# A change to a kernel

A Trainium2 kernel in raw Bass for eight cores. Each change is traced through the code before it is run; then its result is given, and at the end why.

## The inputs

From the reference program:

~~~python
D_MODEL = 1024
BATCH = 8
SEQ = 2048
DEPTH = 1
DEC_BATCH = 128
DEC_SEQ = 4
PAST_LEN = 16384
D_MIX = D_MODEL
D_CONV = D_MIX // 2
D_POOL = D_MIX - D_CONV
POOL_WINDOWS = (2, 4, 8, 16)
N_POOL_GROUPS = len(POOL_WINDOWS)
POOL_GC = D_POOL // N_POOL_GROUPS
POOL_MAX = max(POOL_WINDOWS)
CONV_W = 3
D_IN = 4 * D_CONV + 2 * D_POOL
EPS = 1e-6
def setup_inputs(seed: int = 0) -> dict:
    key = jax.random.key(seed)
    ks = jax.random.split(key, 12)
    f32 = jnp.float32
    x_prompt = jax.random.normal(ks[0], (BATCH, SEQ, D_MODEL), f32)
    x_sample = jax.random.normal(ks[1], (DEC_BATCH, DEC_SEQ, D_MODEL), f32)
    state_conv = jax.random.normal(ks[2], (DEPTH, DEC_BATCH, CONV_W - 1, D_CONV), f32)
    state_pool = jax.random.normal(ks[3], (DEPTH, DEC_BATCH, POOL_MAX - 1, D_POOL), f32)
    norm_g = 1.0 + 0.02 * jax.random.normal(ks[4], (DEPTH, D_MODEL), f32)
    w_in = jax.random.normal(ks[5], (DEPTH, D_MODEL, D_IN), f32) * D_MODEL ** -0.5
    conv_w = jax.random.normal(ks[6], (DEPTH, CONV_W, D_CONV), f32) * CONV_W ** -0.5
    pool_w = jax.random.normal(ks[7], (DEPTH, N_POOL_GROUPS, POOL_GC, POOL_GC), f32) * POOL_GC ** -0.5
    pool_scale = 1.0 + 0.02 * jax.random.normal(ks[8], (DEPTH, D_POOL), f32)
    w_out = jax.random.normal(ks[9], (DEPTH, D_MIX, D_MODEL), f32) * D_MIX ** -0.5
    final_g = 1.0 + 0.02 * jax.random.normal(ks[10], (D_MODEL,), f32)
    return {"x_prompt": x_prompt, "x_sample": x_sample,
            "state_conv": state_conv, "state_pool": state_pool,
            "norm_g": norm_g, "w_in": w_in, "conv_w": conv_w, "pool_w": pool_w,
            "pool_scale": pool_scale, "w_out": w_out, "final_g": final_g}
~~~

## The kernel

This version passes the check below. Parts that the changes do not touch are left out, as marked.

~~~python
import contextlib
import numpy as np
import concourse.bass as bass
import concourse.mybir as mybir
from concourse.bass_utils import run_bass_kernel_spmd
F32 = mybir.dt.float32
BF16 = mybir.dt.bfloat16
AF = mybir.ActivationFunctionType
ALU = mybir.AluOpType
N_CORES = 8
D = 1024
NKC = 8
SEQ = 2048
NS = 16
TPOS = 4
EPS = 1e-6
COL_B, COL_C, COL_U, COL_ZA, COL_V, COL_ZB = 0, 512, 1024, 1536, 2048, 2560
COLS = {"b": COL_B, "c": COL_C, "u": COL_U, "za": COL_ZA, "v": COL_V, "zb": COL_ZB}
WINDOWS = (2, 4, 8, 16)
GS_DOWN = (3, 2, 1, 0)
S = 4
NXS = 8
NH = 3
W_PIECES = [[(COL_V + 128 * g, 128)] for g in GS_DOWN] + [[(COL_ZB, 512)]] + [
# ... lines 25 to 38 left out
W_TABLE, W_RNG, W_TOT = _w_in_layout()
class Count:
    def __init__(self, sem, keys):
        self.sem = sem
        self.keys = list(keys)
        self.number = {k: i + 1 for i, k in enumerate(self.keys)}
        self.raised = 0
    def n(self, key):
        return self.number[key]
    def up(self, key):
        assert self.keys[self.raised] == key, (self.keys[self.raised], key)
        self.raised += 1
        return self.sem
class Steps:
    def __init__(self, sem):
        self.sem = sem
        self.n = 0
    def up(self):
        self.n += 1
        return self.sem
class Engine:
    def __init__(self, e):
        self.e = e
        self.seen = {}
    def wait_ge(self, sem, value):
        if self.seen.get(sem.name, 0) < value:
            self.seen[sem.name] = value
            self.e.wait_ge(sem, value)
def build_program():
    nc = bass.Bass("TRN2", target_bir_lowering=False)
    def din(name, shape):
        return nc.dram_tensor(name, list(shape), F32, kind="ExternalInput")
    def dout(name, shape):
        return nc.dram_tensor(name, list(shape), F32, kind="ExternalOutput")
    xp = din("xp", [SEQ, D]).ap()
    xs_d = din("xs", [NS * TPOS, D]).ap()
    sc_d = din("sc", [2 * NS, 512]).ap()
    sp_d = din("sp", [15 * NS, 512]).ap()
    ng_d = din("ng", [128, D]).ap()
    win_d = din("w_in", [128, W_TOT]).ap()
    cw_d = din("cw", [128, 12]).ap()
    pw_d = din("pw", [4, 128, 128]).ap().rearrange("g c d -> c g d")
    psc_d = din("psc", [128, 4]).ap()
    wout_d = din("w_out", [128, NKC * D]).ap()
    fg_d = din("fg", [128, D]).ap()
    yp = dout("yp", [SEQ, D]).ap()
    ys_d = dout("ys", [NS * TPOS, D]).ap()
    ncp_d = dout("ncp", [2, 512]).ap()
# ... lines 87 to 89 left out
    with contextlib.ExitStack() as es:
        def sb(name, shape, dt=F32):
            return es.enter_context(nc.sbuf_tensor(name, list(shape), dt))
        def ps(name, shape, dt=F32):
            return es.enter_context(nc.psum_tensor(name, list(shape), dt))
        def sem(name):
            return es.enter_context(nc.semaphore(name))
        w_in = sb("w_in_bf", [128, W_TOT], BF16)
        w_out = sb("w_out_bf", [128, 2, NKC, 512], BF16)
        pw = sb("pw_bf", [128, 4, 128], BF16)
        gb = sb("gb", [128, D])
        fgb = sb("fgb", [128, D])
        cw = sb("cw_sb", [128, 12])
        psc = sb("psc_sb", [128, 4])
        ident_bf = sb("ident_bf", [128, 128], BF16)
        ident_f = sb("ident_f", [128, 128])
        invcnt = sb("invcnt", [128, 16])
        neghalf = sb("neghalf", [128, 1])
        tmpfix = sb("tmpfix", [128, 16])
        xt = [sb(f"xt{i}", [128, D]) for i in range(NXS)]
        xt_s = sb("xt_s", [128, D])
        xsb = [sb(f"xsb{i}", [128, D], BF16) for i in range(2)]
        hT = [sb(f"hT{i}", [128, NKC, 512], BF16) for i in range(2)]
        hT_s = sb("hT_s", [128, NKC, 64], BF16)
        NSUB = 17
        ssx = sb("ssx", [128, NSUB])
        rx = sb("rx", [128, NSUB])
# ... lines 117 to 135 left out
        pT = ps("pT", [128, 1024], BF16)
        pP = [ps(f"pP{i}", [128, 512]) for i in range(4)]
        pW = ps("pW", [128, 512])
        pO = [ps("pO0", [128, 512]), ps("pO1", [128, 512])]
        pT3 = pT[:].rearrange("p (k t) -> p k t", k=NKC)
        pO0b3 = pO[0].bitcast(BF16)[:].rearrange("p (k t) -> p k t", k=NKC)
        def rows(gs):
            return 64 if gs == 16 else 128
        def xtile(gs):
            return xt_s if gs == 16 else xt[gs % NXS]
        def ntok(b):
            return 64 if b == S else 512
        def unit(b):
            return 16 if b == S else 1
        def hT_of(b):
            return hT_s if b == S else hT[b % 2]
        def mix_of(b):
            return mix_s if b == S else mix
        def pooled_of(b, g):
            return pooledS[g] if b == S else pooled[g]
        def cu(b, j, lo, hi):
            return cu_ext_s[:, j, lo:hi] if b == S else cu_ext[j][:, lo:hi]
        def vx(b, g, lo, hi):
            return v_ext_s[:, g, lo:hi] if b == S else v_ext[g][:, lo:hi]
        def v_new(b, g):
            return vx(b, g, 15 * unit(b), 15 * unit(b) + ntok(b))
        def cu_new(b, j):
            return cu(b, j, 2 * unit(b), 2 * unit(b) + ntok(b))
        def sbz_of(b, g):
            return sbz_s[:, g, :] if b == S else sbz[g][:, :]
        def sa_of(b, j):
            return sa_s[:, :] if b == S else sa[j % 2][:, :]
        def A_of(b, j):
            return Ab_s[:, :] if b == S else Ab[j % 2][:, :]
        GROUP = {0: (0, S), 1: (1,), 2: (2,), 3: (3,)}
        CHUNKS = []
# ... lines 172 to 176 left out
        PLACE = {c: i for i, c in enumerate(CHUNKS)}
        SUBS = [0, 1, 2, 3, 16] + list(range(4, 16))
        OUTS = [0, 1, 16, 2, 3] + list(range(4, 16))
        BG = [(x, g) for b in range(4) for x in GROUP[b] for g in GS_DOWN]
        BJ = [(x, j) for b in range(4) for j in range(4) for x in GROUP[b]]
        PB = [(b, g) for b in range(4) for g in GS_DOWN]
        PJ = [(b, j) for b in range(4) for j in range(4)]
        SQ = ["warm"] + [("x", gs) for gs in SUBS[:5]] + [("x", gs) for gs in range(4, 8)]
        SQ += [("h", gs) for gs in OUTS[:5]]
        SQ += [("x", gs) for gs in range(8, 12)] + [("h", gs) for gs in range(4, 8)]
        SQ += [("x", gs) for gs in range(12, 16)] + [("h", gs) for gs in range(8, 16)]
        pe_tr = Count(sem("pe_tr"), SUBS)
        pe_ch = Count(sem("pe_ch"), CHUNKS)
        pe_pw = Count(sem("pe_pw"), PB[:4] + [(S, "all")] + PB[4:])
        pe_out = Count(sem("pe_out"), [(gs, h) for gs in OUTS for h in range(2)])
        pe_st = Count(sem("pe_st"), [0, 1, 2, 3, 4, "cs", "vs0", "vs1", "vp", "cp"])
        a_sq = Count(sem("a_sq"), SQ)
        a_ev = Count(sem("a_ev"), [gs for gs in SUBS if gs not in (1, 3)])
        a_ch = Count(sem("a_ch"), [c for c in CHUNKS if c[1] in ("v", "zb", "u", "za")])
        a_t1 = Count(sem("a_t1"), BJ)
        a_st = Count(sem("a_st"), [0, 1, 2, 3, 4, "cs", "vs0", "vs1", "vp", "cp"])
        d_init = Count(sem("d_init"), ["halo"])
        d_xs = Count(sem("d_xs"), [0, 1, 2, 3, 16] + list(range(8, 16)))
        d_ev = Count(sem("d_ev"), [1, 3])
        d_ch = Count(sem("d_ch"), [c for c in CHUNKS if c[1] in ("c", "b")])
        d_pl = Count(sem("d_pl"), BG)
        d_vr = Count(sem("d_vr"), PB[:12])
# ... lines 204 to 206 left out
        d_th = Count(sem("d_th"), [(gs, h) for gs in OUTS for h in range(2)])
        d_ty = Count(sem("d_ty"), OUTS)
        d_own = Steps(sem("d_own"))
        p_id = Count(sem("p_id"), ["neghalf", "bf", "f"])
        p_rx = Count(sem("p_rx"), SUBS)
        p_xs = Count(sem("p_xs"), range(4, 8))
        p_sum = Count(sem("p_sum"), BG)
# ... lines 214 to 217 left out
        m_g = sem("m_g")
        m_const = sem("m_const")
# ... lines 220 to 222 left out
        m_w = [sem(f"m_w{k}") for k in range(len(W_PIECES))]
        m_wo = [sem(f"m_wo{h}") for h in range(2)]
        m_y = [sem(f"m_y{i}") for i in range(NH)]
        def evac(chunk):
            return a_ch if chunk[1] in ("v", "zb", "u", "za") else d_ch
        def x_landed(gs):
            return (m_xs, 16) if gs == 16 else (m_x[gs % NXS], 16 * (gs // NXS + 1))
        def hslot(gs):
            return OUTS.index(gs) % NH
        def stores_of_slot(gs):
            return OUTS.index(gs) // NH
        block = es.enter_context(nc.Block())
        @block.tensor
        def _(t):
            pe = Engine(t)
            def transposes(gs, q, alt=False):
                m = rows(gs)
                bank = pO0b3 if alt else pT3
                if gs in (4, 5, 6, 7):
                    pe.wait_ge(p_xs.sem, p_xs.n(gs))
                else:
                    pe.wait_ge(d_xs.sem, d_xs.n(gs))
                pe.wait_ge(p_id.sem, p_id.n("bf"))
                if alt and gs == 3:
                    pe.wait_ge(d_ev.sem, d_ev.n(1))
                if not alt and a_ev.n(gs) > 1:
                    pe.wait_ge(a_ev.sem, a_ev.n(gs) - 1)
                for kc in range(NKC):
                    ins = t.transpose(out=bank[:, kc, 0:m], in_=xsb[q][0:m, kc * 128:(kc + 1) * 128],
                                      identity=ident_bf[0:m, 0:m])
                ins.then_inc(pe_tr.up(gs), 1)
            def project(b, kind, i):
                c = (b, kind, i)
                place = PLACE[c]
                n = ntok(b)
                bank = pP[place % 4]
                if place >= 4:
                    was = CHUNKS[place - 4]
                    pe.wait_ge(evac(was).sem, evac(was).n(was))
                piece, off, width = W_TABLE[COLS[kind] + 128 * i]
                pe.wait_ge(m_w[piece], 16)
                if kind == "v":
                    for gs in ([16] if b == S else range(4 * b, 4 * b + 4)):
                        if gs in (1, 3):
                            pe.wait_ge(d_ev.sem, d_ev.n(gs))
                        else:
                            pe.wait_ge(a_ev.sem, a_ev.n(gs))
                for kc in range(NKC):
                    ins = t.matmul(bank[:, 0:n], lhsT=w_in[:, off + kc * width:off + kc * width + 128],
                                   rhs=hT_of(b)[:, kc, 0:n], start=(kc == 0), stop=(kc == NKC - 1))
                ins.then_inc(pe_ch.up(c), 1)
            def state_in(i):
                bank = pO[(i + 1) % 2]
                pe.wait_ge(m_stin, 48)
                pe.wait_ge(p_id.sem, p_id.n("f"))
                if i == 1:
                    pe.wait_ge(d_ev.sem, d_ev.n(3))
                if i >= 2:
                    pe.wait_ge(a_st.sem, a_st.n(i - 2))
                if i < 4:
                    t.transpose(out=bank[:, 0:128], in_=hsb[0][:, i * 128:(i + 1) * 128], identity=ident_f[:, :])
                    t.transpose(out=bank[:, 128:240], in_=hsb[0][0:112, 512 + i * 128:512 + (i + 1) * 128],
                                identity=ident_f[0:112, 0:112]).then_inc(pe_st.up(i), 1)
                else:
                    for j in range(4):
                        ins = t.transpose(out=bank[:, j * 32:(j + 1) * 32], in_=hsb[1][0:32, j * 128:(j + 1) * 128],
                                          identity=ident_f[0:32, 0:32])
                    ins.then_inc(pe_st.up(i), 1)
            def pool_map(b, g):
                pe.wait_ge(d_pl.sem, d_pl.n((b, g)))
                pe.wait_ge(m_pw, 16)
                if (b, g) != (0, 3):
                    before = (S, 0) if (b, g) == (1, 3) else PB[PB.index((b, g)) - 1]
                    pe.wait_ge(d_yb.sem, d_yb.n(before))
                t.matmul(pW[:, :], lhsT=pw[:, g, :], rhs=pooled[g][:, :], start=True,
                         stop=True).then_inc(pe_pw.up((b, g)), 1)
            def pool_map_sample():
                pe.wait_ge(d_pl.sem, d_pl.n((S, 0)))
                pe.wait_ge(d_yb.sem, d_yb.n((0, 0)))
                for g in GS_DOWN:
                    ins = t.matmul(pW[:, g * 64:(g + 1) * 64], lhsT=pw[:, g, :], rhs=pooledS[g][:, :], start=True,
                                   stop=True)
                ins.then_inc(pe_pw.up((S, "all")), 1)
# ... lines 306 to 330 left out
            def state_out_sample(part):
# ... lines 332 to 343 left out
                else:
                    pe.wait_ge(a_st.sem, a_st.n("cs"))
                    for g in range(4):
                        ins = t.transpose(out=pP[2][0:112, g * 128:(g + 1) * 128], in_=v_ext_s[:, g, 192:304],
                                          identity=ident_f[:, :])
                    ins.then_inc(pe_st.up("vs1"), 1)
            def state_out_prompt():
                for g in range(4):
                    ins = t.transpose(out=pP[0][0:15, g * 128:(g + 1) * 128], in_=v_ext[g][:, 512:527],
                                      identity=ident_f[:, :])
                ins.then_inc(pe_st.up("vp"), 1)
                for j in range(4):
                    ins = t.transpose(out=pP[1][0:2, j * 128:(j + 1) * 128], in_=cu_ext[j][:, 512:514],
                                      identity=ident_f[:, :])
                ins.then_inc(pe_st.up("cp"), 1)
            for gs in range(4):
                transposes(gs, gs % 2, alt=(gs % 2 == 1))
            for g in GS_DOWN:
                project(0, "v", g)
                if g == 3:
# ... lines 364 to 405 left out
        def _(t):
            act = Engine(t)
            def square(kind, gs):
                m = rows(gs)
                if kind == "x":
                    act.wait_ge(*x_landed(gs))
                else:
                    act.wait_ge(d_th.sem, d_th.n((gs, 1)))
                act.wait_ge(a_sq.sem, a_sq.n((kind, gs)) - 1)
                src = xtile(gs) if kind == "x" else hsb[hslot(gs)]
                dst = ssx if kind == "x" else ssh
                t.activation(out=junk[0:m, :], in_=src[0:m, :], func=AF.Square,
                             accum_out=dst[0:m, gs:gs + 1]).then_inc(a_sq.up((kind, gs)), 1)
            def evacuate(gs):
                m = rows(gs)
                act.wait_ge(pe_tr.sem, pe_tr.n(gs))
                c0 = 0 if gs == 16 else (gs % 4) * 128
                dst = hT_of(S if gs == 16 else gs // 4)
                t.activation(out=dst[:, :, c0:c0 + m], in_=pT3[:, :, 0:m],
                             func=AF.Copy).then_inc(a_ev.up(gs), 1)
            def bank_of(c):
                return pP[PLACE[c] % 4][:, 0:ntok(c[0])]
            def take_v(b, g):
                c = (b, "v", g)
                act.wait_ge(pe_ch.sem, pe_ch.n(c))
                if b == 0:
                    act.wait_ge(d_init.sem, d_init.n("halo"))
                elif b != S:
                    act.wait_ge(d_vr.sem, d_vr.n((b - 1, g)))
                t.activation(out=v_new(b, g), in_=bank_of(c), func=AF.Copy).then_inc(a_ch.up(c), 1)
            def take_zb(b, g):
                c = (b, "zb", g)
                act.wait_ge(pe_ch.sem, pe_ch.n(c))
                if b not in (0, S):
                    act.wait_ge(d_yb.sem, d_yb.n((b - 1, g)))
                t.activation(out=sbz_of(b, g), in_=bank_of(c), func=AF.Silu).then_inc(a_ch.up(c), 1)
            def take_u(b, j):
                c = (b, "u", j)
                act.wait_ge(pe_ch.sem, pe_ch.n(c))
                if b == 0:
                    act.wait_ge(d_init.sem, d_init.n("halo"))
                elif b != S:
                    act.wait_ge(d_cr.sem, d_cr.n((b - 1, j)))
                t.activation(out=cu_new(b, j), in_=bank_of(c), func=AF.Copy).then_inc(a_ch.up(c), 1)
            def sa_A_free(b, j):
                if b == S:
                    return (S, j - 1) if j > 0 else None
                if j >= 2:
                    return (b, j - 2)
                return (b - 1, j + 2) if b > 0 else None
            def take_za(b, j):
                c = (b, "za", j)
                act.wait_ge(pe_ch.sem, pe_ch.n(c))
                if sa_A_free(b, j):
                    act.wait_ge(d_ya.sem, d_ya.n(sa_A_free(b, j)))
                t.activation(out=sa_of(b, j), in_=bank_of(c), func=AF.Silu).then_inc(a_ch.up(c), 1)
            def first_tap(b, j):
                act.wait_ge(d_ch.sem, d_ch.n((b, "c", j)))
                act.wait_ge(m_const, 48)
                if b == S:
                    act.wait_ge(a_st.sem, a_st.n(4))
                if sa_A_free(b, j):
                    act.wait_ge(d_ya.sem, d_ya.n(sa_A_free(b, j)))
                t.activation(out=A_of(b, j), in_=cu(b, j, 0, ntok(b)), func=AF.Copy,
                             scale=cw[:, 3 * j:3 * j + 1]).then_inc(a_t1.up((b, j)), 1)
            def state_in(i):
                bank = pO[(i + 1) % 2]
                act.wait_ge(pe_st.sem, pe_st.n(i))
                if i < 4:
                    t.activation(out=v_ext_s[:, i, 0:240], in_=bank[:, 0:240],
                                 func=AF.Copy).then_inc(a_st.up(i), 1)
                else:
                    t.activation(out=cu_ext_s[:, :, 0:32], in_=bank[:, 0:128].rearrange("p (j c) -> p j c", j=4),
                                 func=AF.Copy).then_inc(a_st.up(i), 1)
            def state_out(key, dst, src, gs):
                act.wait_ge(pe_st.sem, pe_st.n(key))
                act.wait_ge(d_th.sem, d_th.n((gs, 1)))
                t.activation(out=dst, in_=src, func=AF.Copy).then_inc(a_st.up(key), 1)
            act.wait_ge(p_id.sem, p_id.n("neghalf"))
            t.activation(out=junk[:, 0:1], in_=neghalf[:, 0:1], func=AF.Silu).then_inc(a_sq.up("warm"), 1)
            for gs in SUBS[:5]:
                square("x", gs)
            evacuate(0)
            evacuate(2)
            for g in GS_DOWN:
                take_v(0, g)
                if g == 3:
# ... lines 493 to 542 left out
        def _(t):
            dve = Engine(t)
            def normalise(gs, q):
                m = rows(gs)
                dve.wait_ge(p_rx.sem, p_rx.n(gs))
                dve.wait_ge(m_g, 16)
                if gs in (2, 3):
                    dve.wait_ge(pe_tr.sem, pe_tr.n(gs - 2))
                elif gs == 16:
                    dve.wait_ge(pe_tr.sem, pe_tr.n(2))
                elif gs >= 8:
                    dve.wait_ge(pe_tr.sem, pe_tr.n(gs - 2))
                t.scalar_tensor_tensor(out=xsb[q][0:m, :], in0=xtile(gs)[0:m, :], scalar=rx[0:m, gs:gs + 1],
                                       in1=gb[0:m, :], op0=ALU.mult, op1=ALU.mult).then_inc(d_xs.up(gs), 1)
            def evacuate(gs):
                dve.wait_ge(pe_tr.sem, pe_tr.n(gs))
                t.tensor_copy(out=hT[0][:, :, gs * 128:(gs + 1) * 128],
                              in_=pO0b3[:, :, :]).then_inc(d_ev.up(gs), 1)
            def pool_diff(b, g):
                w = WINDOWS[g]
                u = unit(b)
                dve.wait_ge(p_sum.sem, p_sum.n((b, g)))
                first = t.scalar_tensor_tensor(
                    out=pooled_of(b, g)[:, :], in0=wsb[w][:, 15 * u:15 * u + ntok(b)], scalar=1.0 / w,
                    in1=v_new(b, g), op0=ALU.mult, op1=ALU.subtract)
                if b != 0:
                    first.then_inc(d_pl.up((b, g)), 1)
                else:
                    first.then_inc(d_own.up(), 1)
                    dve.wait_ge(d_own.sem, d_own.n)
                    n = w - 1
                    t.tensor_tensor(out=tmpfix[:, 0:n], in0=wsb[w][:, 15:15 + n], in1=invcnt[:, 0:n],
                                    op=ALU.mult).then_inc(d_own.up(), 1)
                    dve.wait_ge(d_own.sem, d_own.n)
                    t.tensor_tensor(out=pooled[g][:, 0:n], in0=tmpfix[:, 0:n], in1=v_ext[g][:, 15:15 + n],
                                    op=ALU.subtract).then_inc(d_pl.up((b, g)), 1)
                if b < 3:
                    dve.wait_ge(d_pl.sem, d_pl.n((b, g)))
                    t.tensor_copy(out=v_ext[g][:, 0:15], in_=v_ext[g][:, 512:527]).then_inc(d_vr.up((b, g)), 1)
            def pool_out(b, g, bank, key):
                dve.wait_ge(pe_pw.sem, pe_pw.n(key))
                dve.wait_ge(a_ch.sem, a_ch.n((b, "zb", g)))
                dve.wait_ge(m_const, 48)
                t.scalar_tensor_tensor(out=mix_of(b)[:, 4 + g, :], in0=bank, scalar=psc[:, g:g + 1],
                                       in1=sbz_of(b, g), op0=ALU.mult, op1=ALU.mult).then_inc(d_yb.up((b, g)), 1)
            def bank_of(c):
                return pP[PLACE[c] % 4][:, 0:ntok(c[0])]
            def times_c(b, j):
                c = (b, "c", j)
                dve.wait_ge(pe_ch.sem, pe_ch.n(c))
                dve.wait_ge(a_ch.sem, a_ch.n((b, "u", j)))
                t.tensor_tensor(out=cu_new(b, j), in0=bank_of(c), in1=cu_new(b, j),
                                op=ALU.mult).then_inc(d_ch.up(c), 1)
            def conv(b, j):
                c = (b, "b", j)
                u = unit(b)
                n = ntok(b)
                A = A_of(b, j)
# ... lines 601 to 618 left out
            def residual(gs):
                m = rows(gs)
                k = hslot(gs)
                for h in range(2):
# ... lines 623 to 625 left out
                    elif gs == 1:
                        dve.wait_ge(a_st.sem, a_st.n(4))
                    elif gs == 16:
                        dve.wait_ge(p_xs.sem, p_xs.n(7))
                    else:
                        dve.wait_ge(m_y[k], 16 * stores_of_slot(gs))
                    t.tensor_tensor(out=hsb[k][0:m, h * 512:(h + 1) * 512], in0=pO[h][0:m, :],
                                    in1=xtile(gs)[0:m, h * 512:(h + 1) * 512],
                                    op=ALU.add).then_inc(d_th.up((gs, h)), 1)
            def out_norm(gs):
                m = rows(gs)
                k = hslot(gs)
                dve.wait_ge(p_rh.sem, p_rh.n(gs))
                dve.wait_ge(a_sq.sem, a_sq.n(("h", gs)))
                t.scalar_tensor_tensor(out=hsb[k][0:m, :], in0=hsb[k][0:m, :], scalar=rh[0:m, gs:gs + 1],
                                       in1=fgb[0:m, :], op0=ALU.mult, op1=ALU.mult).then_inc(d_ty.up(gs), 1)
            for g in range(4):
                t.memset(v_ext[g][:, 0:15], 0.0)
                t.memset(cu_ext[g][:, 0:2], 0.0)
            for i in range(16):
                ins = t.memset(invcnt[:, i:i + 1], 1.0 / (i + 1))
            ins.then_inc(d_init.up("halo"), 1)
            normalise(0, 0)
            normalise(1, 1)
            evacuate(1)
            normalise(2, 0)
            normalise(3, 1)
            evacuate(3)
            normalise(16, 0)
            for g in GS_DOWN:
                pool_diff(0, g)
# ... lines 657 to 696 left out
        def _(t):
            pool = Engine(t)
            def w_piece(k):
                lo, hi = W_RNG[k]
                t.dma_start(out=w_in[:, lo:hi], in_=win_d[:, lo:hi]).then_inc(m_w[k], 16)
            def w_out_half(h):
                t.dma_start(out=w_out[:, h, :, :].rearrange("p k c -> p (k c)"),
                            in_=wout_d[:, h * NKC * 512:(h + 1) * NKC * 512]).then_inc(m_wo[h], 16)
            def rstd(kind, gs):
                m = rows(gs)
                src, dst, done = (ssx, rx, p_rx) if kind == "x" else (ssh, rh, p_rh)
                pool.wait_ge(a_sq.sem, a_sq.n((kind, gs)))
                t.tensor_scalar(out=dst[0:m, gs:gs + 1], in0=src[0:m, gs:gs + 1], scalar1=1.0 / D, scalar2=EPS,
                                op0=ALU.mult, op1=ALU.add).then_inc(p_own.up(), 1)
                pool.wait_ge(p_own.sem, p_own.n)
                t.tensor_tensor(out=dst[0:m, gs:gs + 1], in0=dst[0:m, gs:gs + 1], in1=neghalf[0:m, :],
                                op=ALU.pow).then_inc(done.up(gs), 1)
            def normalise(gs, q):
                for h in range(2):
                    cs = slice(h * 512, (h + 1) * 512)
                    pool.wait_ge(p_rx.sem, p_rx.n(gs))
                    t.tensor_scalar(out=hsb[2][:, cs], in0=xtile(gs)[:, cs], scalar1=rx[:, gs:gs + 1], scalar2=1.0,
                                    op0=ALU.mult, op1=ALU.mult).then_inc(p_own.up(), 1)
                    pool.wait_ge(p_own.sem, p_own.n)
                    pool.wait_ge(m_g, 16)
                    pool.wait_ge(pe_tr.sem, pe_tr.n(16 if gs == 4 else 3 if gs == 5 else gs - 2))
                    ins = t.tensor_tensor(out=xsb[q][:, cs], in0=hsb[2][:, cs], in1=gb[:, cs], op=ALU.mult)
                    ins.then_inc(p_xs.up(gs) if h == 1 else p_own.up(), 1)
            def window_sums(b, g):
                w = WINDOWS[g]
                u = unit(b)
                need = {w: 15}
                ww = w
                while ww > 2:
                    need[ww // 2] = need[ww] - ww // 2
                    ww //= 2
                hi = 15 * u + ntok(b)
                pool.wait_ge(a_ch.sem, a_ch.n((b, "v", g)))
                if b == S:
                    pool.wait_ge(a_st.sem, a_st.n(3 - 0))
                for ww in sorted(need):
                    lo = need[ww] * u
                    sh = ww // 2
                    last = BG.index((b, g))
                    used = [k for k in BG[:last] if WINDOWS[k[1]] == ww]
                    if used:
                        pool.wait_ge(d_pl.sem, d_pl.n(used[-1]))
                    if p_own.n:
                        pool.wait_ge(p_own.sem, p_own.n)
                    if last:
                        pool.wait_ge(p_sum.sem, last)
                    if ww == 2:
                        in0, in1 = vx(b, g, lo, hi), vx(b, g, lo - u, hi - u)
                    else:
                        in0, in1 = wsb[sh][:, lo:hi], wsb[sh][:, lo - sh * u:hi - sh * u]
                    ins = t.tensor_tensor(out=wsb[ww][:, lo:hi], in0=in0, in1=in1, op=ALU.add)
                    ins.then_inc(p_sum.up((b, g)) if ww == w else p_own.up(), 1)
            t.memset(ident_bf[:], 0.0).then_inc(p_own.up(), 1)
            t.memset(ident_f[:], 0.0).then_inc(p_own.up(), 1)
            t.memset(neghalf[:], -0.5).then_inc(p_id.up("neghalf"), 1)
            pool.wait_ge(p_own.sem, 2)
            t.affine_select(out=ident_bf[:], in_=ident_bf[:], compare_op=ALU.not_equal, fill=1.0, base=0,
                            pattern=[[-1, 128]], channel_multiplier=1).then_inc(p_id.up("bf"), 1)
            t.affine_select(out=ident_f[:], in_=ident_f[:], compare_op=ALU.not_equal, fill=1.0, base=0,
                            pattern=[[-1, 128]], channel_multiplier=1).then_inc(p_id.up("f"), 1)
            pool.wait_ge(p_id.sem, p_id.n("neghalf"))
            rstd("x", 0)
            rstd("x", 1)
            pool.wait_ge(*x_landed(2))
            w_piece(0)
            rstd("x", 2)
            rstd("x", 3)
            for k in range(1, 4):
                w_piece(k)
            t.dma_start(out=pw[:], in_=pw_d).then_inc(m_pw, 16)
            rstd("x", 16)
            w_piece(4)
            w_piece(5)
            for g in GS_DOWN:
                window_sums(0, g)
                if g > 0:
                    w_piece(9 - g)
            w_out_half(0)
            w_out_half(1)
            for g in GS_DOWN:
# ... lines 782 to 803 left out
        def _(t):
            sp = Engine(t)
            def load_x(gs):
                if gs == 16:
                    t.dma_start(out=xt_s[0:64, :], in_=xs_d[:, :]).then_inc(m_xs, 16)
                    return
                if gs >= NXS:
                    sp.wait_ge(d_th.sem, d_th.n((gs - NXS, 1)))
                t.dma_start(out=xt[gs % NXS][:, :], in_=xp[gs * 128:(gs + 1) * 128, :]).then_inc(m_x[gs % NXS], 16)
            def store_y(gs):
                m = rows(gs)
                k = hslot(gs)
                sp.wait_ge(d_ty.sem, d_ty.n(gs))
                dst = ys_d[:, :] if gs == 16 else yp[gs * 128:(gs + 1) * 128, :]
                t.dma_start(out=dst, in_=hsb[k][0:m, :]).then_inc(m_y[k], 16)
            def store_state(key, dst, src):
                sp.wait_ge(a_st.sem, a_st.n(key))
                t.dma_start(out=dst, in_=src).then_inc(m_stout, 16)
            load_x(0)
            t.dma_start(out=gb[:], in_=ng_d).then_inc(m_g, 16)
            for gs in (1, 2, 3, 16):
                load_x(gs)
            t.dma_start(out=cw[:], in_=cw_d).then_inc(m_const, 16)
            t.dma_start(out=psc[:], in_=psc_d).then_inc(m_const, 16)
            t.dma_start(out=hsb[0][:, 0:512], in_=sp_d[0:128, :]).then_inc(m_stin, 16)
            t.dma_start(out=hsb[0][0:112, 512:1024], in_=sp_d[128:240, :]).then_inc(m_stin, 16)
            t.dma_start(out=hsb[1][0:32, 0:512], in_=sc_d[:, :]).then_inc(m_stin, 16)
            t.dma_start(out=fgb[:], in_=fg_d).then_inc(m_const, 16)
            sp.wait_ge(m_w[4], 16)
            load_x(4)
            load_x(5)
            sp.wait_ge(m_w[5], 16)
            load_x(6)
            load_x(7)
            for gs in OUTS[:13]:
                store_y(gs)
                if gs + NXS < 16:
                    load_x(gs + NXS)
                if gs == 11:
                    store_state("cs", ncs_d, xt[2][0:32, 0:512])
                    store_state("vs0", nps_d[0:128, :], xt[3][:, 0:512])
            store_y(12)
            store_state("vs1", nps_d[128:240, :], xt[2][0:112, 512:1024])
            store_y(13)
            store_y(14)
            store_state("vp", npp_d, xt[1][0:15, 0:512])
            store_state("cp", ncp_d, xt[1][0:2, 512:1024])
            store_y(15)
            sp.wait_ge(m_stout, 16 * 5)
            for k in range(NH):
                sp.wait_ge(m_y[k], 16 * len([gs for gs in OUTS if hslot(gs) == k]))
            t.nop()
    return nc
_NC_CACHE = {}
def _piece_major(w, pieces):
    outs = []
    for subs in pieces:
        for (c0, n) in subs:
            outs.append(w[:, c0:c0 + n].reshape(NKC, 128, n).transpose(1, 0, 2).reshape(128, NKC * n))
    return np.ascontiguousarray(np.concatenate(outs, axis=1))
def kernel(x_prompt, x_sample, state_conv, state_pool, norm_g, w_in, conv_w, pool_w, pool_scale, w_out, final_g):
    f = np.float32
    x_prompt = np.asarray(x_prompt, f); x_sample = np.asarray(x_sample, f)
    state_conv = np.asarray(state_conv, f); state_pool = np.asarray(state_pool, f)
    w_in2 = _piece_major(np.asarray(w_in, f)[0], W_PIECES)
    w_out2 = _piece_major(np.asarray(w_out, f)[0], [[(0, 512)], [(512, 512)]])
    ng = np.ascontiguousarray(np.broadcast_to(np.asarray(norm_g, f)[0].reshape(1, D), (128, D)))
    fg = np.ascontiguousarray(np.broadcast_to(np.asarray(final_g, f).reshape(1, D), (128, D)))
    cw = np.ascontiguousarray(np.asarray(conv_w, f)[0].T.reshape(4, 128, 3).transpose(1, 0, 2).reshape(128, 12))
    psc = np.ascontiguousarray(np.asarray(pool_scale, f)[0].reshape(4, 128).T)
    pw = np.ascontiguousarray(np.asarray(pool_w, f)[0])
# ... lines 875 to 878 left out
    for c in range(N_CORES):
        sl = slice(NS * c, NS * (c + 1))
        in_maps.append({
            "xp": np.ascontiguousarray(x_prompt[c]),
            "xs": np.ascontiguousarray(x_sample[sl].transpose(1, 0, 2).reshape(NS * TPOS, D)),
            "sc": np.ascontiguousarray(state_conv[0, sl].transpose(1, 0, 2).reshape(2 * NS, 512)),
            "sp": np.ascontiguousarray(state_pool[0, sl].transpose(1, 0, 2).reshape(15 * NS, 512)),
            "ng": ng, "w_in": w_in2, "cw": cw, "pw": pw, "psc": psc, "w_out": w_out2, "fg": fg,
        })
    res = run_bass_kernel_spmd(nc, in_maps, core_ids=list(range(N_CORES)))
    R = res.results
# ... lines 890 to 898 left out
~~~

## The check

Each version is built for the chip and then run in the instruction-level simulator with its race detector on. The run must end, and the outputs must be finite and agree with the reference within bounds. A version can fail by a data race, a semaphore race, a deadlock, NaN or inf, wrong values, a read of memory that it has not written, or a refusal by the build. The simulator fills memory that was never written with NaN and refuses most reads of bytes that still belong to an earlier tile.

## Change 1, to the kernel above

~~~diff
--- before.py
+++ after.py
@@ -74,13 +74,12 @@
     xs_d = din("xs", [NS * TPOS, D]).ap()
     sc_d = din("sc", [2 * NS, 512]).ap()
     sp_d = din("sp", [15 * NS, 512]).ap()
-    ng_d = din("ng", [128, D]).ap()
+    gains_d = din("gains", [1, 2 * D]).ap()
     win_d = din("w_in", [128, W_TOT]).ap()
     cw_d = din("cw", [128, 12]).ap()
     pw_d = din("pw", [4, 128, 128]).ap().rearrange("g c d -> c g d")
     psc_d = din("psc", [128, 4]).ap()
     wout_d = din("w_out", [128, NKC * D]).ap()
-    fg_d = din("fg", [128, D]).ap()
     yp = dout("yp", [SEQ, D]).ap()
     ys_d = dout("ys", [NS * TPOS, D]).ap()
     ncp_d = dout("ncp", [2, 512]).ap()
@@ -105,6 +104,7 @@
         ident_f = sb("ident_f", [128, 128])
         invcnt = sb("invcnt", [128, 16])
         neghalf = sb("neghalf", [128, 1])
+        ones = sb("ones_row", [1, 128])
         tmpfix = sb("tmpfix", [128, 16])
         xt = [sb(f"xt{i}", [128, D]) for i in range(NXS)]
         xt_s = sb("xt_s", [128, D])
@@ -177,6 +177,7 @@
         PLACE = {c: i for i, c in enumerate(CHUNKS)}
         SUBS = [0, 1, 2, 3, 16] + list(range(4, 16))
         OUTS = [0, 1, 16, 2, 3] + list(range(4, 16))
+        HALVES = [(gs, h) for gs in range(4) for h in range(2)] + [16] + list(range(4, 16))
         BG = [(x, g) for b in range(4) for x in GROUP[b] for g in GS_DOWN]
         BJ = [(x, j) for b in range(4) for j in range(4) for x in GROUP[b]]
         PB = [(b, g) for b in range(4) for g in GS_DOWN]
@@ -185,19 +186,22 @@
         SQ += [("h", gs) for gs in OUTS[:5]]
         SQ += [("x", gs) for gs in range(8, 12)] + [("h", gs) for gs in range(4, 8)]
         SQ += [("x", gs) for gs in range(12, 16)] + [("h", gs) for gs in range(8, 16)]
-        pe_tr = Count(sem("pe_tr"), SUBS)
+        pe_g = Count(sem("pe_g"), range(4))
+        pe_tr = Count(sem("pe_tr"), HALVES)
         pe_ch = Count(sem("pe_ch"), CHUNKS)
         pe_pw = Count(sem("pe_pw"), PB[:4] + [(S, "all")] + PB[4:])
         pe_out = Count(sem("pe_out"), [(gs, h) for gs in OUTS for h in range(2)])
         pe_st = Count(sem("pe_st"), [0, 1, 2, 3, 4, "cs", "vs0", "vs1", "vp", "cp"])
         a_sq = Count(sem("a_sq"), SQ)
-        a_ev = Count(sem("a_ev"), [gs for gs in SUBS if gs not in (1, 3)])
+        a_g = Count(sem("a_g"), [2, 3])
+        a_ev = Count(sem("a_ev"), SUBS)
         a_ch = Count(sem("a_ch"), [c for c in CHUNKS if c[1] in ("v", "zb", "u", "za")])
         a_t1 = Count(sem("a_t1"), BJ)
         a_st = Count(sem("a_st"), [0, 1, 2, 3, 4, "cs", "vs0", "vs1", "vp", "cp"])
         d_init = Count(sem("d_init"), ["halo"])
-        d_xs = Count(sem("d_xs"), [0, 1, 2, 3, 16] + list(range(8, 16)))
-        d_ev = Count(sem("d_ev"), [1, 3])
+        d_g = Count(sem("d_g"), [0, 1])
+        d_xs = Count(sem("d_xs"), [k for k in HALVES if k not in range(4, 8)])
+        d_ev = Count(sem("d_ev"), range(4))
         d_ch = Count(sem("d_ch"), [c for c in CHUNKS if c[1] in ("c", "b")])
         d_pl = Count(sem("d_pl"), BG)
         d_vr = Count(sem("d_vr"), PB[:12])
@@ -207,7 +211,7 @@
         d_th = Count(sem("d_th"), [(gs, h) for gs in OUTS for h in range(2)])
         d_ty = Count(sem("d_ty"), OUTS)
         d_own = Steps(sem("d_own"))
-        p_id = Count(sem("p_id"), ["neghalf", "bf", "f"])
+        p_id = Count(sem("p_id"), ["neghalf", "ones", "bf", "f"])
         p_rx = Count(sem("p_rx"), SUBS)
         p_xs = Count(sem("p_xs"), range(4, 8))
         p_sum = Count(sem("p_sum"), BG)
@@ -235,20 +239,35 @@
         @block.tensor
         def _(t):
             pe = Engine(t)
-            def transposes(gs, q, alt=False):
+            def spread_gains():
+                pe.wait_ge(m_g, 32)
+                pe.wait_ge(p_id.sem, p_id.n("ones"))
+                for i in range(4):
+                    t.matmul(pP[i][:, :], lhsT=ones[:, :], rhs=xt[4 + i // 2][0:1, (i % 2) * 512:(i % 2 + 1) * 512], start=True,
+                             stop=True).then_inc(pe_g.up(i), 1)
+            def first_transposes(gs):
+                bank = pO0b3 if gs % 2 else pT3
+                pe.wait_ge(p_id.sem, p_id.n("bf"))
+                if gs >= 2:
+                    pe.wait_ge(a_ev.sem, a_ev.n(gs - 2))
+                    pe.wait_ge(d_ev.sem, d_ev.n(gs - 2))
+                for h in range(2):
+                    pe.wait_ge(d_xs.sem, d_xs.n((gs, h)))
+                    for kc in range(4 * h, 4 * h + 4):
+                        ins = t.transpose(out=bank[:, kc, :], in_=xsb[gs % 2][:, kc * 128:(kc + 1) * 128],
+                                          identity=ident_bf[:, :])
+                    ins.then_inc(pe_tr.up((gs, h)), 1)
+            def transposes(gs, q):
                 m = rows(gs)
-                bank = pO0b3 if alt else pT3
                 if gs in (4, 5, 6, 7):
                     pe.wait_ge(p_xs.sem, p_xs.n(gs))
                 else:
                     pe.wait_ge(d_xs.sem, d_xs.n(gs))
-                pe.wait_ge(p_id.sem, p_id.n("bf"))
-                if alt and gs == 3:
-                    pe.wait_ge(d_ev.sem, d_ev.n(1))
-                if not alt and a_ev.n(gs) > 1:
-                    pe.wait_ge(a_ev.sem, a_ev.n(gs) - 1)
+                if gs == 16:
+                    pe.wait_ge(d_ev.sem, d_ev.n(2))
+                pe.wait_ge(a_ev.sem, a_ev.n(gs) - 1)
                 for kc in range(NKC):
-                    ins = t.transpose(out=bank[:, kc, 0:m], in_=xsb[q][0:m, kc * 128:(kc + 1) * 128],
+                    ins = t.transpose(out=pT3[:, kc, 0:m], in_=xsb[q][0:m, kc * 128:(kc + 1) * 128],
                                       identity=ident_bf[0:m, 0:m])
                 ins.then_inc(pe_tr.up(gs), 1)
             def project(b, kind, i):
@@ -259,14 +278,16 @@
                 if place >= 4:
                     was = CHUNKS[place - 4]
                     pe.wait_ge(evac(was).sem, evac(was).n(was))
+                else:
+                    pe.wait_ge(d_g.sem, d_g.n(1))
+                    pe.wait_ge(a_g.sem, a_g.n(3))
                 piece, off, width = W_TABLE[COLS[kind] + 128 * i]
                 pe.wait_ge(m_w[piece], 16)
                 if kind == "v":
                     for gs in ([16] if b == S else range(4 * b, 4 * b + 4)):
-                        if gs in (1, 3):
+                        pe.wait_ge(a_ev.sem, a_ev.n(gs))
+                        if gs < 4:
                             pe.wait_ge(d_ev.sem, d_ev.n(gs))
-                        else:
-                            pe.wait_ge(a_ev.sem, a_ev.n(gs))
                 for kc in range(NKC):
                     ins = t.matmul(bank[:, 0:n], lhsT=w_in[:, off + kc * width:off + kc * width + 128],
                                    rhs=hT_of(b)[:, kc, 0:n], start=(kc == 0), stop=(kc == NKC - 1))
@@ -276,6 +297,7 @@
                 pe.wait_ge(m_stin, 48)
                 pe.wait_ge(p_id.sem, p_id.n("f"))
                 if i == 1:
+                    pe.wait_ge(a_ev.sem, a_ev.n(3))
                     pe.wait_ge(d_ev.sem, d_ev.n(3))
                 if i >= 2:
                     pe.wait_ge(a_st.sem, a_st.n(i - 2))
@@ -356,8 +378,9 @@
                     ins = t.transpose(out=pP[1][0:2, j * 128:(j + 1) * 128], in_=cu_ext[j][:, 512:514],
                                       identity=ident_f[:, :])
                 ins.then_inc(pe_st.up("cp"), 1)
+            spread_gains()
             for gs in range(4):
-                transposes(gs, gs % 2, alt=(gs % 2 == 1))
+                first_transposes(gs)
             for g in GS_DOWN:
                 project(0, "v", g)
                 if g == 3:
@@ -416,6 +439,10 @@
                 dst = ssx if kind == "x" else ssh
                 t.activation(out=junk[0:m, :], in_=src[0:m, :], func=AF.Square,
                              accum_out=dst[0:m, gs:gs + 1]).then_inc(a_sq.up((kind, gs)), 1)
+            def first_evacuate(gs):
+                act.wait_ge(pe_tr.sem, pe_tr.n((gs, 0)))
+                t.activation(out=hT[0][:, 0:4, gs * 128:(gs + 1) * 128], in_=(pO0b3 if gs % 2 else pT3)[:, 0:4, :],
+                             func=AF.Copy).then_inc(a_ev.up(gs), 1)
             def evacuate(gs):
                 m = rows(gs)
                 act.wait_ge(pe_tr.sem, pe_tr.n(gs))
@@ -461,7 +488,7 @@
                 t.activation(out=sa_of(b, j), in_=bank_of(c), func=AF.Silu).then_inc(a_ch.up(c), 1)
             def first_tap(b, j):
                 act.wait_ge(d_ch.sem, d_ch.n((b, "c", j)))
-                act.wait_ge(m_const, 48)
+                act.wait_ge(m_const, 32)
                 if b == S:
                     act.wait_ge(a_st.sem, a_st.n(4))
                 if sa_A_free(b, j):
@@ -483,10 +510,19 @@
                 t.activation(out=dst, in_=src, func=AF.Copy).then_inc(a_st.up(key), 1)
             act.wait_ge(p_id.sem, p_id.n("neghalf"))
             t.activation(out=junk[:, 0:1], in_=neghalf[:, 0:1], func=AF.Silu).then_inc(a_sq.up("warm"), 1)
-            for gs in SUBS[:5]:
-                square("x", gs)
-            evacuate(0)
-            evacuate(2)
+            for i in (2, 3):
+                act.wait_ge(pe_g.sem, pe_g.n(i))
+                t.activation(out=fgb[:, (i - 2) * 512:(i - 1) * 512], in_=pP[i][:, :],
+                             func=AF.Copy).then_inc(a_g.up(i), 1)
+            square("x", 0)
+            square("x", 1)
+            first_evacuate(0)
+            square("x", 2)
+            first_evacuate(1)
+            square("x", 3)
+            first_evacuate(2)
+            first_evacuate(3)
+            square("x", 16)
             for g in GS_DOWN:
                 take_v(0, g)
                 if g == 3:
@@ -545,19 +581,26 @@
             def normalise(gs, q):
                 m = rows(gs)
                 dve.wait_ge(p_rx.sem, p_rx.n(gs))
-                dve.wait_ge(m_g, 16)
-                if gs in (2, 3):
-                    dve.wait_ge(pe_tr.sem, pe_tr.n(gs - 2))
-                elif gs == 16:
-                    dve.wait_ge(pe_tr.sem, pe_tr.n(2))
+                if gs == 16:
+                    dve.wait_ge(pe_tr.sem, pe_tr.n((2, 1)))
                 elif gs >= 8:
                     dve.wait_ge(pe_tr.sem, pe_tr.n(gs - 2))
                 t.scalar_tensor_tensor(out=xsb[q][0:m, :], in0=xtile(gs)[0:m, :], scalar=rx[0:m, gs:gs + 1],
                                        in1=gb[0:m, :], op0=ALU.mult, op1=ALU.mult).then_inc(d_xs.up(gs), 1)
-            def evacuate(gs):
-                dve.wait_ge(pe_tr.sem, pe_tr.n(gs))
-                t.tensor_copy(out=hT[0][:, :, gs * 128:(gs + 1) * 128],
-                              in_=pO0b3[:, :, :]).then_inc(d_ev.up(gs), 1)
+            def first_normalise(gs):
+                dve.wait_ge(p_rx.sem, p_rx.n(gs))
+                dve.wait_ge(d_g.sem, d_g.n(1))
+                if gs >= 2:
+                    dve.wait_ge(pe_tr.sem, pe_tr.n((gs - 2, 1)))
+                for h in range(2):
+                    cs = slice(h * 512, (h + 1) * 512)
+                    t.scalar_tensor_tensor(out=xsb[gs % 2][:, cs], in0=xt[gs][:, cs], scalar=rx[:, gs:gs + 1],
+                                           in1=gb[:, cs], op0=ALU.mult,
+                                           op1=ALU.mult).then_inc(d_xs.up((gs, h)), 1)
+            def first_evacuate(gs):
+                dve.wait_ge(pe_tr.sem, pe_tr.n((gs, 1)))
+                t.tensor_copy(out=hT[0][:, 4:8, gs * 128:(gs + 1) * 128],
+                              in_=(pO0b3 if gs % 2 else pT3)[:, 4:8, :]).then_inc(d_ev.up(gs), 1)
             def pool_diff(b, g):
                 w = WINDOWS[g]
                 u = unit(b)
@@ -582,7 +625,7 @@
             def pool_out(b, g, bank, key):
                 dve.wait_ge(pe_pw.sem, pe_pw.n(key))
                 dve.wait_ge(a_ch.sem, a_ch.n((b, "zb", g)))
-                dve.wait_ge(m_const, 48)
+                dve.wait_ge(m_const, 32)
                 t.scalar_tensor_tensor(out=mix_of(b)[:, 4 + g, :], in0=bank, scalar=psc[:, g:g + 1],
                                        in1=sbz_of(b, g), op0=ALU.mult, op1=ALU.mult).then_inc(d_yb.up((b, g)), 1)
             def bank_of(c):
@@ -636,6 +679,7 @@
                 m = rows(gs)
                 k = hslot(gs)
                 dve.wait_ge(p_rh.sem, p_rh.n(gs))
+                dve.wait_ge(a_g.sem, a_g.n(3))
                 dve.wait_ge(a_sq.sem, a_sq.n(("h", gs)))
                 t.scalar_tensor_tensor(out=hsb[k][0:m, :], in0=hsb[k][0:m, :], scalar=rh[0:m, gs:gs + 1],
                                        in1=fgb[0:m, :], op0=ALU.mult, op1=ALU.mult).then_inc(d_ty.up(gs), 1)
@@ -645,12 +689,12 @@
             for i in range(16):
                 ins = t.memset(invcnt[:, i:i + 1], 1.0 / (i + 1))
             ins.then_inc(d_init.up("halo"), 1)
-            normalise(0, 0)
-            normalise(1, 1)
-            evacuate(1)
-            normalise(2, 0)
-            normalise(3, 1)
-            evacuate(3)
+            for i in range(2):
+                dve.wait_ge(pe_g.sem, pe_g.n(i))
+                t.tensor_copy(out=gb[:, i * 512:(i + 1) * 512], in_=pP[i][:, :]).then_inc(d_g.up(i), 1)
+            for gs in range(4):
+                first_normalise(gs)
+                first_evacuate(gs)
             normalise(16, 0)
             for g in GS_DOWN:
                 pool_diff(0, g)
@@ -718,8 +762,8 @@
                     t.tensor_scalar(out=hsb[2][:, cs], in0=xtile(gs)[:, cs], scalar1=rx[:, gs:gs + 1], scalar2=1.0,
                                     op0=ALU.mult, op1=ALU.mult).then_inc(p_own.up(), 1)
                     pool.wait_ge(p_own.sem, p_own.n)
-                    pool.wait_ge(m_g, 16)
-                    pool.wait_ge(pe_tr.sem, pe_tr.n(16 if gs == 4 else 3 if gs == 5 else gs - 2))
+                    pool.wait_ge(d_g.sem, d_g.n(1))
+                    pool.wait_ge(pe_tr.sem, pe_tr.n((3, 1) if gs == 4 else 16 if gs == 5 else gs - 2))
                     ins = t.tensor_tensor(out=xsb[q][:, cs], in0=hsb[2][:, cs], in1=gb[:, cs], op=ALU.mult)
                     ins.then_inc(p_xs.up(gs) if h == 1 else p_own.up(), 1)
             def window_sums(b, g):
@@ -751,9 +795,10 @@
                         in0, in1 = wsb[sh][:, lo:hi], wsb[sh][:, lo - sh * u:hi - sh * u]
                     ins = t.tensor_tensor(out=wsb[ww][:, lo:hi], in0=in0, in1=in1, op=ALU.add)
                     ins.then_inc(p_sum.up((b, g)) if ww == w else p_own.up(), 1)
+            t.memset(neghalf[:], -0.5).then_inc(p_id.up("neghalf"), 1)
+            t.memset(ones[:], 1.0).then_inc(p_id.up("ones"), 1)
             t.memset(ident_bf[:], 0.0).then_inc(p_own.up(), 1)
             t.memset(ident_f[:], 0.0).then_inc(p_own.up(), 1)
-            t.memset(neghalf[:], -0.5).then_inc(p_id.up("neghalf"), 1)
             pool.wait_ge(p_own.sem, 2)
             t.affine_select(out=ident_bf[:], in_=ident_bf[:], compare_op=ALU.not_equal, fill=1.0, base=0,
                             pattern=[[-1, 128]], channel_multiplier=1).then_inc(p_id.up("bf"), 1)
@@ -762,20 +807,21 @@
             pool.wait_ge(p_id.sem, p_id.n("neghalf"))
             rstd("x", 0)
             rstd("x", 1)
-            pool.wait_ge(*x_landed(2))
             w_piece(0)
             rstd("x", 2)
+            w_piece(1)
             rstd("x", 3)
-            for k in range(1, 4):
-                w_piece(k)
+            w_piece(2)
+            w_piece(3)
+            w_piece(4)
             t.dma_start(out=pw[:], in_=pw_d).then_inc(m_pw, 16)
+            w_piece(5)
+            w_piece(6)
             rstd("x", 16)
-            w_piece(4)
-            w_piece(5)
+            w_piece(7)
+            w_piece(8)
             for g in GS_DOWN:
                 window_sums(0, g)
-                if g > 0:
-                    w_piece(9 - g)
             w_out_half(0)
             w_out_half(1)
             for g in GS_DOWN:
@@ -819,20 +865,20 @@
             def store_state(key, dst, src):
                 sp.wait_ge(a_st.sem, a_st.n(key))
                 t.dma_start(out=dst, in_=src).then_inc(m_stout, 16)
-            load_x(0)
-            t.dma_start(out=gb[:], in_=ng_d).then_inc(m_g, 16)
-            for gs in (1, 2, 3, 16):
+            for i in range(2):
+                t.dma_start(out=xt[4 + i][0:1, :], in_=gains_d[:, i * D:(i + 1) * D]).then_inc(m_g, 16)
+            for gs in (0, 1, 2, 3, 16):
                 load_x(gs)
             t.dma_start(out=cw[:], in_=cw_d).then_inc(m_const, 16)
             t.dma_start(out=psc[:], in_=psc_d).then_inc(m_const, 16)
             t.dma_start(out=hsb[0][:, 0:512], in_=sp_d[0:128, :]).then_inc(m_stin, 16)
             t.dma_start(out=hsb[0][0:112, 512:1024], in_=sp_d[128:240, :]).then_inc(m_stin, 16)
             t.dma_start(out=hsb[1][0:32, 0:512], in_=sc_d[:, :]).then_inc(m_stin, 16)
-            t.dma_start(out=fgb[:], in_=fg_d).then_inc(m_const, 16)
-            sp.wait_ge(m_w[4], 16)
+            sp.wait_ge(m_w[5], 16)
+            sp.wait_ge(pe_g.sem, pe_g.n(3))
             load_x(4)
             load_x(5)
-            sp.wait_ge(m_w[5], 16)
+            sp.wait_ge(m_w[6], 16)
             load_x(6)
             load_x(7)
             for gs in OUTS[:13]:
@@ -867,8 +913,7 @@
     state_conv = np.asarray(state_conv, f); state_pool = np.asarray(state_pool, f)
     w_in2 = _piece_major(np.asarray(w_in, f)[0], W_PIECES)
     w_out2 = _piece_major(np.asarray(w_out, f)[0], [[(0, 512)], [(512, 512)]])
-    ng = np.ascontiguousarray(np.broadcast_to(np.asarray(norm_g, f)[0].reshape(1, D), (128, D)))
-    fg = np.ascontiguousarray(np.broadcast_to(np.asarray(final_g, f).reshape(1, D), (128, D)))
+    gains = np.ascontiguousarray(np.concatenate([np.asarray(norm_g, f)[0], np.asarray(final_g, f)]).reshape(1, 2 * D))
     cw = np.ascontiguousarray(np.asarray(conv_w, f)[0].T.reshape(4, 128, 3).transpose(1, 0, 2).reshape(128, 12))
     psc = np.ascontiguousarray(np.asarray(pool_scale, f)[0].reshape(4, 128).T)
     pw = np.ascontiguousarray(np.asarray(pool_w, f)[0])
@@ -883,7 +928,7 @@
             "xs": np.ascontiguousarray(x_sample[sl].transpose(1, 0, 2).reshape(NS * TPOS, D)),
             "sc": np.ascontiguousarray(state_conv[0, sl].transpose(1, 0, 2).reshape(2 * NS, 512)),
             "sp": np.ascontiguousarray(state_pool[0, sl].transpose(1, 0, 2).reshape(15 * NS, 512)),
-            "ng": ng, "w_in": w_in2, "cw": cw, "pw": pw, "psc": psc, "w_out": w_out2, "fg": fg,
+            "gains": gains, "w_in": w_in2, "cw": cw, "pw": pw, "psc": psc, "w_out": w_out2,
         })
     res = run_bass_kernel_spmd(nc, in_maps, core_ids=list(range(N_CORES)))
     R = res.results
~~~

### Trace

1. Hunks in order.
   - Inputs: `ng` and `fg` become one `gains` [1, 2048].
   - New tile `ones` [1,128].
   - `HALVES` keys for `pe_tr` and `d_xs`; new `pe_g`, `a_g`, `d_g`; `a_ev` over all `SUBS`; `d_ev` over 0..3; `p_id` gains "ones".
   - PE: `spread_gains` into pP[0..3], `first_transposes` in halves on pT/pO0, new waits in `transposes`, `project` and `state_in`.
   - ACT: copies to `fgb`, `first_evacuate` of kc 0..3, `m_const` 32, new order of squares.
   - DVE: copies to `gb`, `first_normalise`, `first_evacuate` of kc 4..7, `m_const` 32, an `a_g` wait in `out_norm`.
   - Pool: `normalise` waits, memset order, weight-piece order.
   - SP: gains rows into xt[4] and xt[5], later `load_x(4)` and `load_x(5)`.
   - Host: arrays to match.

2. Gains path. Two DMAs write `xt[4 + i][0:1, :]`, each raising `m_g` by 16. PE waits `m_g` 32, the full count, and `p_id` "ones" = 2. Each matmul has K=1, M=128, N=512: fp32 output of 2 KiB, one bank, with start=True. Both operands start at partition 0. i=0,1 read xt[4] (norm gain), i=2,3 read xt[5] (final gain). DVE copies pP[0], pP[1] to `gb`; ACT copies pP[2], pP[3] to `fgb`. Does `load_x(4)` overwrite the row early? `sp.wait_ge(pe_g.sem, pe_g.n(3))` is 4, after all four matmuls. Closed by that line.

3. Reuse of pP. Chunks at places 0..3 had no wait before. The new else branch waits `d_g` 2 and `a_g` 2, so both pairs of banks are empty. Readers of `gb`: DVE waits `d_g` 2 in `first_normalise`; Pool waits `d_g` 2. `fgb` is read only in the printed `out_norm`, which waits `a_g.n(3)` = 2. Closed.

4. `m_const` now has two printed DMAs, total 32, and both printed waits say 32. `conv` is partly left out; whether it waits on this semaphore is not printed.

5. Pool memsets. `p_id` goes up as neghalf 1, ones 2, bf 3, f 4, which matches the list. `p_own` reaches 2 before the affine selects. `ones` is written before PE reads it. Closed by `pe.wait_ge(p_id.sem, p_id.n("ones"))`.

6. Could the start deadlock?
   - ACT does squares 0 and 1, then waits `pe_tr (0,0)` = 1.
   - That needs `d_xs (0,0)` = 1, then `p_rx` 1, then the square of 0: all earlier.
   - DVE waits `pe_tr (0,1)` = 2, then goes to gs=1, whose rstd follows square 1.
   - PE at gs=2 waits `a_ev` 1 and `d_ev` 1: supplied.
   - ACT's `first_evacuate(2)` waits `pe_tr (2,0)` = 5; square 2 was issued before.
   - Last trip gs=3: PE waits `a_ev` 2 and `d_ev` 2, ACT waits 7, DVE waits 8.
   - Square 16 comes after, as `SQ` and rstd order it.
   No cycle in the printed lines. SP waits `m_w[5]` and `m_w[6]`; Pool issues both before `rstd("x", 16)`. Closed.

7. Weight pieces. Old order issued 0..5, then 9-g for g=3,2,1, that is 6, 7, 8. The new order issues 0..8 once each. Closed; only `_w_in_layout` is not printed in full.

8. xsb reuse. `first_normalise(2)` waits `pe_tr (0,1)` and gs=3 waits (1,1), the last reader halves. `normalise(16, 0)` waits (2,1), the last reader of xsb[0]. Pool's waits are exchanged: gs=4 now waits (3,1)=8 and gs=5 waits 16=9, where 4 formerly waited on 16. That fits q=1 for gs=4 and not q=0. The calls that give q are left out, as are the waits between. A possible weakness, not decided.

9. Later bank use. `transposes(16)` on pT waits `d_ev.n(2)` = 3 and `a_ev` 4, so both halves of gs=2 are out. `state_in(1)` on pO[0] waits `a_ev.n(3)` and `d_ev.n(3)`. Closed.

10. The split bank itself. pT is [128,1024] bf16 = 2048 bytes per partition, exactly one PSUM bank; the pO0 view is likewise one bank. kc 0..3 is bytes 0..1023 and kc 4..7 bytes 1024..2047 of that same bank, across all 128 partitions. PE for gs=0:
   - transposes kc 0..3, then `ins.then_inc(pe_tr.up((gs, h)), 1)` gives 1;
   - waits `d_xs (0,1)` = 2;
   - transposes kc 4..7 into the same bank, giving 2.
   ACT's `act.wait_ge(pe_tr.sem, pe_tr.n((gs, 0)))` passes at 1 and reads `[:, 0:4, :]` from that bank. Is there a PE wait on `a_ev` between the halves? The only `a_ev` wait in `first_transposes` stands before the h loop and is for gs-2. So the PE write of half 1 and the ACT read of half 0 are unordered, in the same bank and all four quadrants.

11. The byte ranges are disjoint; does that save it? The Trainium skill's PSUM page says TensorE writes and ScalarE reads on one bank and quadrant raise `PSUM_COLLISION` even at disjoint columns, and that two readers collide as well. The second case is here too: DVE waits only `pe_tr (gs,1)` and reads `[:, 4:8, :]`, while ACT may still read `[:, 0:4, :]`. Nothing orders DVE after `a_ev(gs)`. The same holds for gs=1,2,3.

12. The replaced code did not have this: it raised `pe_tr` once after all eight transposes, and each bank had a single evacuating engine, ACT for pT and DVE for pO0.

13. Values would be right if the accesses did not collide: hT columns 0..3 come from ACT and 4..7 from DVE, and `project` waits both `a_ev` and `d_ev`. A bf16 transpose overwrites and never accumulates, so the half-1 write does not disturb half-0 data.

14. Weighing. First met is the unordered sharing of pT at gs=0, PE write against ACT read, then ACT read against DVE read. It is missing from every schedule's ordering, though whether the accesses overlap in time depends on timing. The exchanged waits for xsb at gs=4 rank second and are undecided. No deadlock, unwritten read or illegal operand appears in the printed lines. The forecast is a PSUM bank conflict; the remaining doubt is whether the detector counts disjoint bytes of one bank.

Verdict before the run: it fails with a data race (chance of passing: 23 in 100).

### Result

The version failed with a data race.

~~~text
PsumBankConflict: PSUM bank conflict (core 0): Activation READ(pT) and the earlier PE WRITE(pT) both use PSUM bank 0, partitions 0-31, and nothing orders them: the earlier instruction is PE instruction #12 and engine Activation is only synchronized with PE instructions through #8.
Prior Instruction I-62 :  PE Matmult out=[dt.bfloat16@pT_set+896:[[1024, 128], [1, 128]]] in=[dt.bfloat16@ident_bf_set:[[128, 128], [1, 128]], dt.bfloat16@xsb0_set+896:[[1024, 128], [1, 128]]] start_tensor_calc=True stop_tensor_calc=True is_transpose=True tile_size=(128, 128) tile_position=(0, 0)  update:S[pe_tr]++1
Current Instruction I-1757 : ACT Activation out=[dt.bfloat16@hT0_set:[[4096, 128], [512, 4], [1, 128]]] in=[dt.bfloat16@pT_set:[[1024, 128], [1, 512]], 0, 1, 0] func=ActivationFunctionType.Copy  update:S[a_ev]++1
~~~

## Trying a fix

Step 10 found it. PE instructions #1 to #4 spread the gains and #5 to #8 are half 0; #12, I-62 at pT+896, is kc 7 of half 1. ACT's I-1757 reads kc 0..3 after `pe_tr` 1, hence synchronized only through #8. Step 11's ACT and DVE reads share banks too.

~~~diff
--- before.py
+++ after.py
@@ -140,4 +140,8 @@
         pT3 = pT[:].rearrange("p (k t) -> p k t", k=NKC)
         pO0b3 = pO[0].bitcast(BF16)[:].rearrange("p (k t) -> p k t", k=NKC)
+        pO1b3 = pO[1].bitcast(BF16)[:].rearrange("p (k t) -> p k t", k=NKC)
+        pWb3 = pW.bitcast(BF16)[:].rearrange("p (k t) -> p k t", k=NKC)
+        def first_bank(gs, h):
+            return (pT3, pO1b3, pO0b3, pWb3)[2 * h + gs % 2]
         def rows(gs):
             return 64 if gs == 16 else 128
@@ -247,5 +251,4 @@
                              stop=True).then_inc(pe_g.up(i), 1)
             def first_transposes(gs):
-                bank = pO0b3 if gs % 2 else pT3
                 pe.wait_ge(p_id.sem, p_id.n("bf"))
                 if gs >= 2:
@@ -253,4 +256,5 @@
                     pe.wait_ge(d_ev.sem, d_ev.n(gs - 2))
                 for h in range(2):
+                    bank = first_bank(gs, h)
                     pe.wait_ge(d_xs.sem, d_xs.n((gs, h)))
                     for kc in range(4 * h, 4 * h + 4):
@@ -442,5 +446,5 @@
             def first_evacuate(gs):
                 act.wait_ge(pe_tr.sem, pe_tr.n((gs, 0)))
-                t.activation(out=hT[0][:, 0:4, gs * 128:(gs + 1) * 128], in_=(pO0b3 if gs % 2 else pT3)[:, 0:4, :],
+                t.activation(out=hT[0][:, 0:4, gs * 128:(gs + 1) * 128], in_=first_bank(gs, 0)[:, 0:4, :],
                              func=AF.Copy).then_inc(a_ev.up(gs), 1)
             def evacuate(gs):
@@ -601,5 +605,5 @@
                 dve.wait_ge(pe_tr.sem, pe_tr.n((gs, 1)))
                 t.tensor_copy(out=hT[0][:, 4:8, gs * 128:(gs + 1) * 128],
-                              in_=(pO0b3 if gs % 2 else pT3)[:, 4:8, :]).then_inc(d_ev.up(gs), 1)
+                              in_=first_bank(gs, 1)[:, 4:8, :]).then_inc(d_ev.up(gs), 1)
             def pool_diff(b, g):
                 w = WINDOWS[g]
~~~

ACT alone reads pT and pO[1], DVE alone pO[0] and pW. The `gs - 2` waits guard reuse; `project(0, "v", 3)` waits for all eight evacuations before `state_in` or `pool_map` can write those banks. No count or PSUM total changes. The remaining risks are the exchanged xsb waits at gs=4 and gs=5, likely covered by left-out sample window sums, and a left-out `m_const` wait. Neither outweighs the closed fault. Chance of passing: 86 in 100.

The patched version passed the check.

The pass confirms that separate banks clear the conflict; no chip run was made. The patch cures the fault and keeps both half-wise signals and both evacuating engines. It takes only two more banks, `pO[1]` and `pW`, while the sub-tiles 0 to 3 are transposed. The forecast's "ACT alone reads pT and pO[1], DVE alone pO[0] and pW" holds for `first_evacuate` only: ACT's `state_in(1)` reads `pO[0]`, and `residual` on DVE reads `pO[1]`. Its risks over left-out lines were guesses, marked likely for the xsb waits.

## Why change 1 failed

The rule that decides is the detector's and the Trainium skill's PSUM page's: two engines' accesses to one bank and quadrant need an order even where their bytes are disjoint. Before the change, `pe_tr` rose once, after all eight transposes, and one engine emptied each bank. On a chip, the page says, such an overlap raises `PSUM_COLLISION` and colliding reads mostly return wrong data, so `hT` is at risk whenever the two overlap in time.

The trace in hindsight. Steps 10 and 11 decided it, and both hold. The result settles the doubt left in step 14: the detector does count disjoint bytes of one bank. Step 11's second conflict, ACT reading against DVE reading, is not in the message and was not run by itself; in the patched version the two engines read different banks there. The xsb question of step 8 rested on left-out calls; the patched version keeps those waits and passes the simulator, which says nothing more about a chip. Step 4 also rested partly on left-out `conv`, and step 7 on `W_PIECES`, which is cut in the print as well as `_w_in_layout`.

To carry over. When a change signals part of a PSUM bank early, or gives its halves to two evacuating engines, check that every access by another engine to that bank and quadrant is ordered, even where the bytes are disjoint.
